# A change to a kernel

A Trainium2 kernel in raw Bass. Each change is traced through the code before it is run; then its result is given, and at the end why.

## The inputs

From the reference program:

~~~python
D_MODEL = 1024
BATCH = 1
SEQ = 1024
DEPTH = 2
GRID_W = 64
CTX_LEN = 256
CHUNK = 128
A_HEADS = 4
A_HEAD_DIM = 128
A_W = A_HEADS * A_HEAD_DIM
B_GROUPS = 4
B_GROUP_DIM = 128
B_W = B_GROUPS * B_GROUP_DIM
AB_IN = 3 * A_W + 2 * B_W
AB_OUT = A_W + B_W
C_HEADS = 16
C_KV_HEADS = 4
C_GROUP = C_HEADS // C_KV_HEADS
C_HEAD_DIM = 64
C_Q_W = C_HEADS * C_HEAD_DIM
C_KV_W = C_KV_HEADS * C_HEAD_DIM
C_IN = 2 * C_Q_W + 2 * C_KV_W
WINDOW = 128
Q_BLOCK = 128
ROPE_BASE = 10000.0
NORM_EPS = 1e-6
NEG_INF = -1e30
N_EVEN = (DEPTH + 1) // 2
N_ODD = DEPTH // 2
DEPTH_2 = 1
D_MIX = D_MODEL
ATTN_WIDTH = D_MIX // 2
HEAD_DIM = 64
N_HEADS = ATTN_WIDTH // HEAD_DIM
CONV_WIDTH = D_MIX - ATTN_WIDTH
CONV_GROUPS = CONV_WIDTH // HEAD_DIM
CONV_K = 31
D_IN = 3 * ATTN_WIDTH + N_HEADS + 2 * CONV_WIDTH
D_FF = int(math.ceil((8 * D_MODEL / 3) / 256) * 256)
N_MOD = 6
EPS = 1e-6
_drawn_inputs = setup_inputs
def setup_inputs(seed=0):
    out = dict(first_inputs(seed))
    for name, value in second_inputs(seed + 1).items():
        if name != "x":
            out[name + "_2"] = value
    return out
def setup_inputs(seed=0):
    import zlib
    import numpy as np
    out = dict(_drawn_inputs(seed))
    spreads = {}
    factors = {'ctx': 4.029,
     'norm_g': 7.674,
     'ada_b': 2.875,
     'v_norm_g': 8.0,
     'spatial_b': 8.0,
     'sink_logit': 8.0,
     'final_g': 2.745,
     'conv_b_2': 40.727,
     'conv_ln_g_2': 16.024,
     'conv_ln_b_2': 64.0,
     'mix_pre_g_2': 3.199,
     'mix_post_g_2': 10.475,
     'ffn_pre_g_2': 3.107,
     'ffn_post_g_2': 12.303,
     'ada_b_2': 3.614}
    for name, (base, spread) in spreads.items():
        noise = np.random.default_rng([zlib.crc32(name.encode()), seed]).standard_normal(out[name].shape)
        drawn = base * np.exp(spread * noise) if base else spread * noise
        out[name] = __import__('jax').numpy.asarray(drawn.astype(out[name].dtype))
    for name, factor in factors.items():
        out[name] = (out[name] * factor).astype(out[name].dtype)
    return out
~~~

## The kernel

This version passes the check below. Parts that the changes do not touch are left out, as marked.

~~~python
import math
from contextlib import ExitStack
import numpy as np
import concourse.bass as bass
from concourse import mybir
F32 = mybir.dt.float32
F32R = mybir.dt.float32r
ALU = mybir.AluOpType
ACT = mybir.ActivationFunctionType
AX = mybir.AxisListType
P = 128
D = 1024
KT = D // P
T = 1024
C = 256
HALF = 512
# ... lines 17 to 21 left out
TAPS = 31
# ... lines 23 to 32 left out
WSLOTS, RSLOTS = 8, 4
# ... lines 34 to 75 left out
def plan():
    tl, slots = [], []
    def slot(kind, src, job):
        slots.append((kind, src, job))
        return len(slots) - 1
    def lin(name, layer, group, part, ws, kts=KT, kind="lin", mid=None, last=False, h="H", **kw):
        tl.append(dict(kind=kind, name=name, layer=layer, group=group, part=part, ws=ws, kts=kts,
                       mid=mid, last=last, h=h, **kw))
    def weights(layer, group, kts=KT):
        return [slot("split", (layer, group, k), None) for k in range(kts)]
    def ev(kind, name, **kw):
        tl.append(dict(kind=kind, name=name, **kw))
    def ada_beside(*vs):
        return [(v, k, x, slot("raw", ("ada", v, k, x), None)) for v in vs for k in range(KT) for x in range(2)]
    def adav(v, n):
        ws = [slot("raw", ("ada", v, k, n), None) for k in range(KT)]
# ... lines 92 to 173 left out
    for g, p in ((0, "h0"), (1, "h0"), (0, "h1"), (0, "c"), (1, "h1"), (1, "c")):
# ... lines 175 to 180 left out
        lin(("abo", g, p), "abo", g, p, w[g], last=p != "h1", midk=7 if p == "c" else 5,
            mid={(0, "h0"): ("adac", 4, 1), (0, "h1"): ("stat", 1, "h0"), (1, "c"): ("stat", 1, "h1")}.get((g, p)))
# ... lines 183 to 194 left out
        tiles = [(v, k, x, slot("raw", ("ada", v, k, x), None)) for k in range(4 * half, 4 * half + 4) for x in range(2)]
        ev("adapool", ("adapool", v, half), ada=tiles, after=("H", "apply", 1, "c", KT - 1))
    ada_pool(6, 0)
    for p in x3:
        lin(("kv", p), "c", "kv", p, w, last=p == "c", kind="kv",
            mid=("stat", 1, "c") if p == "h0" else None)
# ... lines 201 to 206 left out
    for g in range(2):
# ... lines 208 to 212 left out
        for p in x2:
            mid = {(1, "h0"): ("adac", 5, 0), (1, "h1"): ("adac", 5, 1)}.get((g, p))
# ... lines 215 to 219 left out
            if early:
                mid = ("adac", early, None)
# ... lines 222 to 235 left out
    for p in x2:
        for g in (0, 1):
# ... lines 238 to 242 left out
            lin(("co", g, p), "co", g, p, w, last=True, midk=4,
                mid=("adac", late, None) if late else ("stat", 2, "h0"))
            if late:
                ev("adapost", ("adapost", late, None), v=late, n=None)
# ... lines 247 to 249 left out
    for name, p in (("cv", "h0"), ("cg", "h0"), ("cv", "h1"), ("cg", "h1")):
        if (name, p) == ("cv", "h1"):
# ... lines 252 to 267 stand in the diff
    for name in ("q2", "k2", "v2"):
        w = weights("b2", name)
        for p in x2:
            if (name, p) == ("v2", "h1"):
                ev("csum", "csum")
                ev("cmean", ("cmean", "x"))
            else:
                i = SPLITS.index((name, p))
                ev("conv", ("conv", i), i=i)
            lin((name, p), "b2", name, p, w, last=p == "h1", kind="tok" if name == "v2" else "lin", midk=3,
                mid=("cmean", "x") if (name, p) == ("v2", "h1") else None)
# ... lines 279 to 286 left out
    def stats(n, p, mid=False):
# ... lines 288 to 292 left out
    for g, p in ((0, "h0"), (1, "h0"), (0, "h1"), (1, "h1")):
# ... lines 294 to 300 left out
        lin(("wo", g, p), "wo", g, p, w, last=True, midk=(1, 3)[g],
            mid={(0, "h1"): ("stat", 3, "h0"), (1, "h1"): ("stat", 4, "h0")}.get((g, p)))
# ... lines 303 to 308 left out
    def hidden(ch, p, w, last=True, **kw):
        lin(("fi", ch, p), "fi", ch, p, w, last=last, **kw)
    def hidden_out(ch, p, w, last=True, gs=(0, 1)):
# ... lines 312 to 323 left out
    ws = [out_weights(0), out_weights(1)]
# ... lines 325 to 358 left out
def program(nc, a, marks, old):
    TL, SLOTS = plan()
    ctx = ExitStack()
    with ctx:
        slab = ctx.enter_context(nc.sbuf_tensor("slab", [P, 212000 // 4], F32))
        base = [None]
        def at(name, shape, dt, off):
            return nc.alloc_sbuf_tensor_at(name, [P] + shape, dt, offset=BASE + off)
        BASE = 16512
        HREG, WREG, XREG = 0, 81920, 122880
# ... lines 369 to 372 left out
        XRAW = at("XRAW", [10, D], F32, HREG)
        WH, WL = at("WH", [WSLOTS, HALF], F32R, WREG), at("WL", [WSLOTS, HALF], F32R, WREG + 16384)
# ... lines 375 to 380 stand in the diff
            t = at(name, shape, dt, o[0])
            o[0] += -(-n // 32) * 32
            return t
        TM = [small(f"TM{i}", [HALF]) for i in range(3)]
        SUM, RST = small("SUM", [HALF]), small("RST", [HALF])
# ... lines 386 to 388 left out
        ATMP = [at(f"ATMP{x}", [HALF], F32, o_) for x, o_ in enumerate((HREG + 57408, MREG + 20480, XREG + 32768))]
# ... lines 390 to 399 left out
        CS = small("CS", [KT, 4])
# ... lines 401 to 430 left out
        CA = at("CA", [4, T], F32, XREG)
# ... lines 432 to 453 left out
        OUTS = [at(f"OUTS{b}", [2048], F32, HREG + 8192 * b) for b in range(2)]
        Y = at("Y", [KT, T], F32, M)
        LR = [at(f"LR{b}", [KT, HALF], F32, (HREG + 65536, M + 16384)[b]) for b in range(2)]
        PS = ctx.enter_context(nc.psum_tensor("PS", [P, 8, HALF], F32))
# ... lines 458 to 469 left out
        def did(semaphore, *names, by=1):
            counts[semaphore.name] = counts.get(semaphore.name, 0) + by
            for n in names:
                marks[n] = (semaphore, counts[semaphore.name])
        def so_far(semaphore):
            return counts[semaphore.name]
        def upto(*name):
            return of(*name)[1]
        def of(*name):
            name = name[0] if len(name) == 1 else name
            if not old:
                return products_done, 1
            s, v = old[name]
            return semaphores[s.name], v
# ... lines 484 to 487 left out
        products_done, scalar_done = sem("products_done"), sem("scalar_done")
        vector_done, gpsimd_done = sem("vector_done"), sem("gpsimd_done")
        rows_loaded, x_loaded, tables_loaded = sem("rows_loaded"), sem("x_loaded"), sem("tables_loaded")
        late_loaded, spilled, cum_stored = sem("late_loaded"), sem("spilled"), sem("cum_stored")
        raw_loaded = [sem(f"raw_loaded{r}") for r in range(RSLOTS)]
# ... lines 493 to 576 left out
        TB = {w: {x: n for n, x in enumerate(TILES[w])} for w in "cf"}
# ... lines 578 to 583 left out
        def step_at(u, at, steps):
            z = (u - at) // 4
# ... lines 586 to 598 stand in the diff
            if e["kind"] in ("attc", "attf") or (e["kind"] == "conv" and e["i"] == -3):
                order.append((e["name"], e))
            if e["kind"] == "csum":
                order.append(("conv_over", e))
        setof, prev, lastin = {}, {}, {0: None, 1: None}
        cur, only = 0, None
        for name, e in order:
            if e["kind"] == "conv":
                setof["conv"], only = cur, 1 - cur
                prev["conv"] = [lastin[cur]]
# ... lines 609 to 635 left out
        def bank(name, b, n=HALF, p0=0, p1=P):
            return PS[p0:p1, 4 * setof[name] + b, 0:n]
        def hs(part, k, lo):
            off, n = PARTS[part]
            if part == "c":
                return (HCL if lo else HCH)[:, k, :]
            return (HXL if lo else HXH)[:, k, off:off + n]
# ... lines 643 to 675 left out
        def _(sp):
# ... lines 677 to 822 left out
            for n, (kind, src, _) in enumerate(SLOTS):
                beside(n)
# ... lines 825 to 831 stand in the diff
                if l == "ada":
                    v, n2 = g, src[3]
                    m, c0 = (a["ada_w"][v // 3], (v % 3) * D) if v < 6 else (a["ada_w_2"][0], (v - 6) * D)
                    s = [m[rows, c0 + n2 * HALF:c0 + (n2 + 1) * HALF]]
                elif l == "ab":
                    c0 = ("u", "v", "ga", "xb", "gb").index(g) * HALF
                    s = [a["w_in_ab"][0][rows, c0:c0 + HALF]]
# ... lines 839 to 842 left out
                elif l == "wo":
                    s = [a["w_o_2"][0][rows, g * HALF:(g + 1) * HALF]]
                elif l == "c":
                    c0 = 1024 if g == "kv" else (0 if g[0] == "q" else 1536) + g[1] * HALF
                    s = [a["w_in_c"][0][rows, c0:c0 + HALF]]
# ... lines 848 to 853 stand in the diff
                elif l == "fo":
                    ch, gg = g
# ... lines 856 to 859 left out
                for i, x in enumerate(s):
                    sp.dma_start(dst[:, i * wd:(i + 1) * wd], x).then_inc(raw_loaded[r], 16)
                    did(raw_loaded[r], ("raw", n), by=16)
        @block.gpsimd
# ... lines 864 to 872 stand in the diff
                    pool.wait_ge(products_done, upto("job", ("ada", 0)))
                sw = WPOS[n]
                g.tensor_scalar(WH[:, sw, 0:m], RAW[:, r, 0:m], 1.0, 0.0, ALU.mult, ALU.add).then_inc(gpsimd_done, 1)
                did(gpsimd_done, ("whi", n))
                pool.wait_ge(gpsimd_done, so_far(gpsimd_done))
                g.tensor_tensor(WL[:, sw, 0:m], RAW[:, r, 0:m], WH[:, sw, 0:m].bitcast(F32), ALU.subtract).then_inc(gpsimd_done, 1)
                did(gpsimd_done, ("w", n), ("rawfree", n))
            done = [0]
            def split_until(n):
                while done[0] < min(n, len(SLOTS)):
# ... lines 883 to 893 left out
            def ada_tile(v, k, x, n):
                acc, cond = ada_acc(v, None, x)[:, :], CS[:, k, 2:3] if v >= 6 else CS[:, k, 0:1]
                pool.wait_ge(raw_loaded[n % RSLOTS], upto("raw", n))
                if k == 0:
                    g.tensor_scalar(acc, RAW[:, n % RSLOTS, :], cond, 0.0, ALU.mult, ALU.add).then_inc(gpsimd_done, 1)
# ... lines 899 to 906 left out
            for e in TL:
                if e["kind"] == "conv":
                    ahead = sorted({x["ws"][-1] for x in TL[TL.index(e):] if x.get("ws")})
                    split_until(ahead[0] + 1)
                    for x, t_ in CONV_TAPS[slice(*CONV_SHARES.get(e["i"], (0, 0)))]:
# ... lines 912 to 918 left out
                        dst = CA[:, 3, x * HALF:(x + 1) * HALF] if t_ == TAPS - 1 else ACC3[:, x, :]
# ... lines 920 to 973 left out
        def _(pe):
            mm = nc.tensor.matmul
            def three(out, wh, wl, xh, xl, first, last, group=True):
                kw = {} if group else {"skip_group_check": True}
                mm(out, wh, xh, start=first, stop=False, **kw)
                mm(out, wh, xl, start=False, stop=False, **kw)
                return mm(out, wl, xh, start=False, stop=last, **kw)
            def stat(name, n, part):
# ... lines 982 to 984 left out
                for job_before in prev[name]:
                    pe.wait_ge(*of("free", job_before))
# ... lines 987 to 994 left out
            def conv_sums(name):
                for job_before in prev[name]:
                    pe.wait_ge(*of("free", job_before))
# ... lines 998 to 1002 left out
            def ada_sums(name, v, n):
                for job_before in prev[name]:
                    pe.wait_ge(*of("free", job_before))
                for x in range(2):
                    pe.wait_ge(*of("ada_acc", v, n, KT - 1, x))
                    for j in range(4):
                        c0 = 2 * (4 * n + j) + x if n is not None else 2 * (4 * x + j)
                        ins = mm(bank(name, 0)[:, c0:c0 + 1], ada_acc(v, n, x)[:, j * P:(j + 1) * P], ONF[:, 0:1],
# ... lines 1011 to 1020 stand in the diff
                if kind not in ("attc", "attf", "stat") and not by_bank:
                    for job_before in prev[name]:
                        pe.wait_ge(*of("free", job_before))
                if kind == "params":
                    pe.wait_ge(rows_loaded, upto("rows"))
                    for b in range(3):
                        nr = (P, 64, 124)[b]
                        ins = nc.tensor.transpose(PS[:, 0, b * P:b * P + nr], PROW[0:nr, b, :], IDF[0:nr, 0:nr])
# ... lines 1029 to 1038 left out
                elif kind == "ada":
                    pe.wait_ge(scalar_done, upto("cs"))
                    cond = 0 if e["v"] < 6 else 2
                    for i in range(16):
                        k, b = i // 2, i % 2
                        if i % 4 == 0:
                            pe.wait_ge(*of("early", e["v"], i // 4))
# ... lines 1046 to 1067 left out
                elif kind in ("lin", "tok", "kv"):
# ... lines 1069 to 1071 left out
                    for k in range(kts):
                        sw = WPOS[e["ws"][k]]
                        pe.wait_ge(gpsimd_done, upto("w", e["ws"][k]))
                        if e["h"] == "H":
                            pe.wait_ge(vector_done, upto("H", mk[0], mk[1], part, k))
                            xh, xl = hs(part, k, 0), hs(part, k, 1)
# ... lines 1078 to 1081 left out
                        if kind == "lin":
                            for j in range(4):
                                if f and by_bank:
# ... lines 1085 to 1096 stand in the diff
                                ins = three(bank(name, j, n), WH[:, sw, ws], WL[:, sw, ws], xh, xl, f, l)
                            for tb in range(n // P):
                                ts = slice(tb * P, (tb + 1) * P)
                                o_ = bank(name, 2 + tb // 2)[:, (tb % 2) * 256:(tb % 2) * 256 + 256]
                                ins = three(o_, xh[:, ts], xl[:, ts], WH[:, sw, 256:512], WL[:, sw, 256:512],
                                            f and tb % 2 == 0, l, group=False)
                        nm = []
# ... lines 1104 to 1113 stand in the diff
                            elif e["mid"][0] == "cmean":
                                conv_sums(e["mid"])
                            else:
                                stat(e["mid"], e["mid"][1], e["mid"][2])
                elif kind == "chan":
                    part, half = e["part"], e["half"]
                    pe.wait_ge(vector_done, upto("xbs", "c") if part == "c" else upto("signal", half // 2))
# ... lines 1121 to 1130 left out
                elif kind == "spat":
                    part = e["part"]
                    pe.wait_ge(vector_done, upto("small_split"))
                    for tb in range(PARTS[part][1] // P):
                        pe.wait_ge(vector_done, upto("vn", part, tb))
                        for h in range(4):
                            c_ = slice(h * P, (h + 1) * P)
# ... lines 1138 to 1141 left out
                elif kind == "dft":
                    for x, r in enumerate((e["odd"], e["odd"] + 2)):
                        for q in range(2):
                            for i in range(2):
# ... lines 1146 to 1149 left out
                                for cs in range(2):
                                    w_ = slice(cs * 256, cs * 256 + 256)
                                    for b in range(2):
                                        c0 = (2 * b + q) * 256 + cs * P
                                        dst = bank(name, 2 * x + b)[:, q * 256:q * 256 + 256]
                                        ins = three(dst, HXH[:, hk, c0:c0 + P], HXL[:, hk, c0:c0 + P],
                                                    WH[:, WPOS[n], w_], WL[:, WPOS[n], w_], i + cs == 0, i + cs == 2)
                                if q == 1:
                                    ins.then_inc(products_done, 1)
                                    did(products_done, ("used", n), ("job", name), ("dftr", r))
                elif kind == "dftc":
                    pe.wait_ge(vector_done, upto("AB", 9))
                    hc = [x[:, :, :].rearrange("p k c -> p (k c)") for x in (HCH, HCL)]
                    for kt in range(2):
                        n = e["ws"][kt]
                        pe.wait_ge(gpsimd_done, upto("w", n))
                        for cs in range(2):
                            w_ = slice(cs * 256, cs * 256 + 256)
                            for g in range(4):
# ... lines 1169 to 1184 stand in the diff
                    conv_sums(name)
                elif kind == "out":
                    off = PARTS[e["part"]][0] + e["half"] * 256
# ... lines 1188 to 1194 left out
                elif kind == "attc":
                    for job_before in prev[name]:
                        pe.wait_ge(*of("free", job_before))
                    pe.wait_ge(vector_done, upto("nsk"))
                    tiles = spread("c")
                    for u in range(max(tiles) + PV_LAG["c"] + 1):
# ... lines 1201 to 1225 left out
                        for z, ti in tiles.get(u - PV_LAG["c"], []):
# ... lines 1227 to 1229 left out
                            last = ti == tile_count(z, "c") - 1
# ... lines 1231 to 1247 left out
                elif kind == "attf":
# ... lines 1249 to 1252 left out
                    for u in range(max(tiles) + PV_LAG["f"] + 1):
# ... lines 1254 to 1274 left out
                        for z, j in tiles.get(u - PV_LAG["f"], []):
                            tb, hd, G = TB["f"][z, j], z // 2, z % 2
                            c0 = max(0, j - 4 * G) * P
                            last = j == 4 * G + 3
# ... lines 1279 to 1299 left out
        def _(act):
# ... lines 1301 to 1323 left out
            def weights_high2(z, j):
                tb, c0 = TB["f"][z, j], max(0, j - 4 * (z % 2)) * P
# ... lines 1326 to 1370 left out
            for e in TL:
# ... lines 1372 to 1431 left out
                elif kind in ("stat", "statpost"):
                    n = e["n"]
                    w = PARTS[part][1]
                    nm = ("stat", n, part)
# ... lines 1436 to 1473 left out
                elif kind == "reload":
                    n = e["n"]
                    if n == 0:
                        act.wait_ge(vector_done, upto("H", "ysplit", 0, "c", 7))
                        act.wait_ge(scalar_done, so_far(scalar_done))
                        act.dma_start(XC[:, :, :], XCD).then_inc(x_loaded, 16)
                        did(x_loaded, ("reload", n), by=16)
# ... lines 1481 to 1485 left out
                        act.wait_ge(spilled, upto("ust"))
                    act.dma_start(XX[:, :, :], XR).then_inc(x_loaded, 16)
# ... lines 1488 to 1494 stand in the diff
                        A(XX[:, 4:8, 0:HALF], PS[:, 4 * setof[name]:4 * setof[name] + 4, :], ACT.Copy).then_inc(scalar_done, 1)
                        did(scalar_done, "xb0", ("free", name))
                    elif layer == "ab" and group == "xb" and part == "h1":
                        pass
                    elif layer == "ab" and group == "xb":
# ... lines 1500 to 1503 left out
                    elif layer == "ab" and group in ("u", "gb"):
                        act.wait_ge(spilled, upto("spill", 0))
                        act.wait_ge(vector_done, upto("H", "apply", 0, "c" if part == "c" else "h1", 7))
# ... lines 1507 to 1510 left out
                        dst = XC[:, k0:k0 + 4, :] if part == "c" else XX[:, k0:k0 + 4, off:off + w]
                        A(dst, src, f).then_inc(scalar_done, 1)
                        did(scalar_done, (group, part), ("free", name))
                    elif layer == "ab" and group == "ga":
                        for j in range(4):
                            for use_before in tm_before(name, j):
                                act.wait_ge(*of("tm", use_before))
# ... lines 1518 to 1529 left out
                    elif layer == "c" and group == "kv":
                        per = 1 if part == "c" else 2
                        for j in range(2):
                            for use_before in tm_before(name, per * j):
                                act.wait_ge(*of("tm", use_before))
# ... lines 1535 to 1542 left out
                        for j in range(2):
# ... lines 1544 to 1548 left out
                            c0 = T if part == "c" else off
                            A(KS[0:64, 2 * j, c0:c0 + w], src[0:64, :], ACT.Copy).then_inc(scalar_done, 1)
                            did(scalar_done, ("khi", part, j, 0))
                            A(KS[64:P, 2 * j + 1, c0:c0 + w], src[64:P, :], ACT.Copy).then_inc(scalar_done, 1)
                            did(scalar_done, ("khi", part, j, 1))
                    elif layer == "c":
                        if group[0] == "q":
# ... lines 1556 to 1561 stand in the diff
                                    high_q(name, j - 1)
                                if j > 1:
                                    store_q(name, j - 2, 1)
                            high_q(name, 3)
                            store_q(name, 2, 1)
                            store_q(name, 3, 1)
                        else:
# ... lines 1569 to 1574 stand in the diff
                                act.dma_start(GD[:, group[1] * 4 + j, off:off + w],
                                              tm(name, j)).then_inc(stage_free[TMAT[(name, j)] % 3], 16)
                                did(stage_free[TMAT[(name, j)] % 3], ("tm", (name, j)), by=16)
                    elif layer == "b2":
                        if group == "cv":
# ... lines 1580 to 1591 stand in the diff
                            at_ = SPLITS.index(name)
# ... lines 1593 to 1598 stand in the diff
                            for j in range(4):
                                act.wait_ge(scalar_done, upto("shi", name, j))
                                act.dma_start(split_home(group, off, j, 0), SPH[j][:, :].bitcast(F32) if group != "v2" else
                                              SPH[j][:, :].bitcast(F32).rearrange("p (h n) -> p h n", n=64)).then_inc(split_stored[j], 16)
                                did(split_stored[j], ("sps", name, j), by=16)
                            if group == "v2":
                                store_low(name)
                    elif layer == "wo":
# ... lines 1607 to 1612 stand in the diff
                        ch = group
# ... lines 1614 to 1619 stand in the diff
                            act.wait_ge(vector_done, upto("av", ch, part, j))
                            at_ = FI.index((ch, part))
# ... lines 1622 to 1625 left out
                    elif layer == "fo" and e["ch"] == 0:
                        src = PS[:, 4 * setof[name]:4 * setof[name] + 4, 0:w]
# ... lines 1628 to 1780 left out
                elif kind == "out":
# ... lines 1782 to 1786 left out
                    dst = OUTS[b][:, :]
# ... lines 1788 to 1868 left out
        def _(dve):
# ... lines 1870 to 1914 left out
            for e in TL:
# ... lines 1916 to 2045 left out
                elif kind in ("lin", "tok", "kv"):
                    layer, group = e["layer"], e["group"]
# ... lines 2048 to 2110 left out
                    elif layer == "c" and group == "kv":
                        dve.wait_ge(products_done, upto("job", name))
                        per = 1 if part == "c" else 2
                        c0 = T if part == "c" else off
# ... lines 2115 to 2122 left out
                        for j in range(2):
# ... lines 2124 to 2132 left out
                            v.tensor_tensor(KS[0:64, 2 * j + 1, c0:c0 + w], src[64:P, :],
                                                KS[64:P, 2 * j + 1, c0:c0 + w].bitcast(F32), ALU.subtract).then_inc(vector_done, 1)
# ... lines 2135 to 2141 left out
                    elif layer == "b2" and group == "cg":
                        for j in range(4):
# ... lines 2144 to 2146 left out
                            v.tensor_tensor(x, x, tm(name, j, w), ALU.mult).then_inc(vector_done, 1)
                            did(vector_done, ("ug2", part), ("tm", (name, j)))
                    elif layer == "b2" and group in ("q2", "k2", "v2"):
                        at_ = SPLITS.index(name)
                        for j in range(4):
# ... lines 2152 to 2155 left out
                            if group == "q2":
                                v.scalar_tensor_tensor(SPL[j][:, :], bank(name, j), -SCALE, hi, ALU.mult,
                                                       ALU.subtract).then_inc(vector_done, 1)
                            else:
                                v.tensor_tensor(SPL[j][:, :], bank(name, j), hi, ALU.subtract).then_inc(vector_done, 1)
                            did(vector_done, ("slo", name, j), ("free", name), ("freeb", name, j))
                    elif layer == "fi":
# ... lines 2163 to 2168 stand in the diff
                            dve.wait_ge(scalar_done, upto("ahi", ch, part, j))
                            v.tensor_tensor(AHL[:, j, aslice(ch, part)], tm(name, j), AHH[:, j, aslice(ch, part)].bitcast(F32),
                                                ALU.subtract).then_inc(vector_done, 1)
                            did(vector_done, ("A", ch, part, j), ("tm", (name, j)))
                    elif layer == "fo" and e["ch"] > 0:
# ... lines 2174 to 2178 left out
                        v.tensor_tensor(y, PS[:, 4 * setof[name]:4 * setof[name] + 4, 0:w], y, ALU.add).then_inc(vector_done, 1)
                        did(vector_done, ("yadd", e["ch"], group, part),
                            ("free", name), *[("X", 5, part, group * 4 + j) for j in range(4)])
                elif kind == "spat":
# ... lines 2183 to 2185 left out
                    for h in range(4):
                        for use_before in tm_before(name, h):
                            dve.wait_ge(*of("tm", use_before))
# ... lines 2189 to 2191 left out
                        v.scalar_tensor_tensor(t_, src, col("v_norm_g", h), sb, ALU.mult, ALU.add).then_inc(vector_done, 1)
# ... lines 2193 to 2195 left out
                        v.tensor_tensor(x, x, tm(name, h, w), ALU.mult).then_inc(vector_done, 1)
# ... lines 2197 to 2261 left out
                elif kind == "resid":
# ... lines 2263 to 2266 left out
                    def scaled(k):
                        for use_before in tm_before(name, k):
                            dve.wait_ge(*of("tm", use_before))
                        v.tensor_tensor(tm(name, k, w), ys(part, k), rstd_of(n, part, w), ALU.mult).then_inc(vector_done, 1)
                        did(vector_done, ("rt", n, part, k))
                    scaled(0)
                    for k in range(KT):
# ... lines 2274 to 2277 left out
                        v.scalar_tensor_tensor(x, tm(name, k, w), CO[:, 6 if n == 3 else 7, k:k + 1], x, ALU.mult, ALU.add).then_inc(vector_done, 1)
                        did(vector_done, ("X", 4, part, k) if n == 3 else ("xfin", part, k), ("tm", (name, k)),
                            *([("free", ("stat", n, part))] if name in HOME else []))
                elif kind == "conv":
                    i = e["i"]
                    if i == -3:
                        dve.wait_ge(vector_done, upto("ug2", "h0"))
                        dve.wait_ge(vector_done, upto("upad"))
                        for job_before in prev["conv"]:
                            dve.wait_ge(*of("free", job_before))
                    if i == 0:
                        dve.wait_ge(vector_done, upto("ug2", "h1"))
                    for j, t_, x in CONV_STEPS[slice(*CONV_PARTS[i])]:
                        wc = PC[:, 256 + 4 * t_ + j:257 + 4 * t_ + j]
                        src, acc = U[:, j, x * HALF + t_:(x + 1) * HALF + t_], bank("conv", CONV_BANK[j, x])
# ... lines 2293 to 2298 stand in the diff
                            dve.wait_ge(vector_done, upto("conv", j, t_ - 1, x))
                            if t_ == TAPS - 1:
                                dve.wait_ge(spilled, upto("spill", 2))
                            dst = acc if t_ < TAPS - 1 else CA[:, j, x * HALF:(x + 1) * HALF]
                            v.scalar_tensor_tensor(dst, src, wc, acc, ALU.mult, ALU.add).then_inc(vector_done, 1)
                        did(vector_done, ("conv", j, t_, x), ("free", "conv"))
                elif kind == "csum":
                    for j in range(1, 4):
                        dve.wait_ge(vector_done, so_far(vector_done))
                        if j == 3:
                            dve.wait_ge(gpsimd_done, upto("conv", 3, TAPS - 1, 1))
                        v.tensor_tensor(CSUM[:, :], CA[:, j, :], CA[:, 0, :] if j == 1 else CSUM[:, :],
                                        ALU.add).then_inc(vector_done, 1)
                        did(vector_done, "cmean_sum")
                elif kind == "flog":
                    dve.wait_ge(products_done, upto("job", name))
# ... lines 2315 to 2321 stand in the diff
                    v.tensor_scalar(FC, FA, 0.0, None, ALU.min).then_inc(vector_done, 1)
                    did(vector_done, "fmin")
                    dve.wait_ge(scalar_done, upto("fln"))
                    v.tensor_tensor(FC, FC, FB, ALU.subtract).then_inc(vector_done, 1)
# ... lines 2326 to 2329 left out
                    v.tensor_tensor_scan(FB, FA, FC, 0.0, ALU.mult, ALU.add).then_inc(vector_done, 1)
                    did(vector_done, "cum")
                elif kind == "cmean":
                    dve.wait_ge(scalar_done, upto("cmu"))
                    for j in range(4):
                        v.tensor_tensor(CA[:, j, :], CA[:, j, :], CRST[:, :], ALU.subtract).then_inc(vector_done, 1)
                        did(vector_done, ("cc", j))
                    for j in range(1, 4):
# ... lines 2338 to 2340 left out
                        v.tensor_tensor(CSUM[:, :], CSQ[j % 2][:, :], CSQ[0][:, :] if j == 1 else CSUM[:, :],
                                        ALU.add).then_inc(vector_done, 1)
# ... lines 2343 to 2391 left out
                elif kind == "attf":
# ... lines 2393 to 2396 left out
                    def low2(z, j):
                        tb, c0 = TB["f"][z, j], max(0, j - 4 * (z % 2)) * P
# ... lines 2399 to 2460 left out
~~~

## The check

Each version is built for the chip and then run in the instruction-level simulator with its race detector on. The run must end, and the outputs must be finite and agree with the reference within bounds. A version can fail by a data race, a semaphore race, a deadlock, NaN or inf, wrong values, a read of memory that it has not written, or a refusal by the build. The simulator fills memory that was never written with NaN and refuses most reads of bytes that still belong to an earlier tile. The race detector takes semaphore waits and drains, with what follows from them, as order. Queue order serves between TensorE's matmuls and transposes, except in the row-tile case below; on another engine it does not order a compute instruction's write after an earlier compute instruction's read, whatever the distance. It also counts as data races, when nothing orders them, two engines on one PSUM bank and 32-partition quadrant, reads included; two matmuls from different row tiles of one tiling mode into one bank and quadrant; and two Pool instructions in which different Q7 cores both read or both write the same 16 partitions, the cores being counted from each operand's start partition. A wait on an engine's compute instruction covers its earlier compute instructions. Most reads of SBUF or PSUM bytes last written under another tensor's name are refused, padding included.

## Change 1, to the kernel above

~~~diff
--- before.py
+++ after.py
@@ -252,16 +252,18 @@
             for x in x2:
                 ev("xw", ("xw", x), part=x)
             ev("conv", ("conv", -3), i=-3)
+            w_f = slot("split", ("b2", "f", 0), None)
         if (name, p) == ("cg", "h1"):
             ev("spill", ("spill", 2), n=2)
-            ev("flog", "flog", ws=weights("b2", "f"))
+            ev("flog", "flog")
         w = weights("b2", name)
         if (name, p) == ("cg", "h1"):
             ev("conv", ("conv", -2), i=-2)
             ev("conv", ("conv", -1), i=-1)
         if (name, p) == ("cv", "h0"):
             ev("statpost", ("statpost", 2, "h1"), n=2, part="h1")
-        lin((name, p), "b2", name, p, w, last=True, midk=6, mid=("stat", 2, "h1") if (name, p) == ("cv", "h0") else None)
+        lin((name, p), "b2", name, p, w, last=True, midk=6,
+            mid=("stat", 2, "h1") if (name, p) == ("cv", "h0") else None, gates=w_f if (name, p) == ("cv", "h1") else None)
         if (name, p) == ("cv", "h0"):
             normed2("h1", 0, range(KT))
     ev("mask2", "mask2")
@@ -375,6 +377,7 @@
         RAW = at("RAW", [RSLOTS, HALF], F32, WREG + 32768)
         EARLY = [at("EARLY0", [16, HALF], F32, WREG), at("EARLY1", [16, HALF], F32, HREG + 40960)]
         XX, XC = at("XX", [KT, T], F32, XREG), at("XC", [KT, C], F32, XREG + 32768)
+        WFH, WFL = (at(f"WF{x}", [8 * KT], F32R, XREG + 32768 + 256 * i) for i, x in enumerate("HL"))
         o = [MREG + 32768]
         def small(name, shape, dt=F32):
             n = 4 * int(np.prod(shape))
@@ -586,13 +589,13 @@
             return z if (u - at) % 4 == 0 and 0 <= z < steps else None
         def key_blocks(z):
             return list(range(1 if z % 8 in (0, 7) else 0, 5))
-        splits = [n for n, x in enumerate(SLOTS) if x[0] == "split"]
+        splits = [n for n, x in enumerate(SLOTS) if x[0] == "split" and x[1][:2] != ("b2", "f")]
         WPOS = {n: i % WSLOTS for i, n in enumerate(splits)}
         WPREV = {n: splits[i - WSLOTS] for i, n in enumerate(splits) if i >= WSLOTS}
         order = []
         for e in TL:
             if e["kind"] in ("params", "tx", "ada", "adac", "stat", "lin", "tok", "kv", "chan", "spat", "dft",
-                             "dftc", "flog", "out", "small", "adasum", "cvarsum"):
+                             "dftc", "out", "small", "adasum", "cvarsum"):
                 order.append((e["name"], e))
                 if e.get("mid"):
                     order.append((e["mid"], e))
@@ -825,7 +828,7 @@
                 r = n % RSLOTS
                 if n >= RSLOTS:
                     sp.wait_ge(*of("rawfree", n - RSLOTS))
-                w = 8 if src[:2] == ("b2", "f") else HALF
+                w = 8 * KT if src[:2] == ("b2", "f") else HALF
                 dst = RAW[:, r, 0:w]
                 l, g, k = src[0], src[1], src[2]
                 rows = slice(k * P, (k + 1) * P)
@@ -848,6 +851,13 @@
                 elif l == "b2":
                     c0 = {"q2": 0, "k2": 512, "v2": 1024, "f": 1536, "cv": 1544, "cg": 2056}[g]
                     s = [a["w_in_2"][0][rows, c0:c0 + w]]
+                    if g == "f":
+                        with nc.allow_non_contiguous_dma(reason="eight columns"):
+                            sp.dma_start(dst.rearrange("p (k f) -> p k f", f=8),
+                                         a["w_in_2"][0].rearrange("(k p) n -> p k n", p=P)[:, :, c0:c0 + 8]
+                                         ).then_inc(raw_loaded[r], 16)
+                        did(raw_loaded[r], ("raw", n), by=16)
+                        continue
                 elif l == "fi":
                     m = a["w_ffn_in_2"][0]
                     s = [m[rows, g * 256:(g + 1) * 256], m[rows, HID + g * 256:HID + (g + 1) * 256]]
@@ -864,9 +874,15 @@
         def _(pool):
             g = nc.gpsimd
             def split(n):
-                r, w = n % RSLOTS, n % WSLOTS
-                m = 8 if SLOTS[n][1][:2] == ("b2", "f") else HALF
+                r, m = n % RSLOTS, HALF
                 pool.wait_ge(raw_loaded[n % RSLOTS], upto("raw", n))
+                if SLOTS[n][1][:2] == ("b2", "f"):
+                    g.tensor_scalar(WFH[:, :], RAW[:, r, 0:8 * KT], 1.0, 0.0, ALU.mult, ALU.add).then_inc(gpsimd_done, 1)
+                    did(gpsimd_done, ("whi", n))
+                    pool.wait_ge(gpsimd_done, upto("whi", n))
+                    g.tensor_tensor(WFL[:, :], RAW[:, r, 0:8 * KT], WFH[:, :].bitcast(F32), ALU.subtract).then_inc(gpsimd_done, 1)
+                    did(gpsimd_done, ("w", n), ("rawfree", n))
+                    return
                 if n in WPREV:
                     pool.wait_ge(products_done, upto("used", WPREV[n]))
                 else:
@@ -1011,10 +1027,23 @@
                                  start=True, stop=True)
                 ins.then_inc(products_done, 1)
                 did(products_done, ("job", name))
+            def gate_logits(k, n):
+                if k == 0:
+                    pe.wait_ge(gpsimd_done, upto("w", n))
+                    for job_before in prev["conv"]:
+                        pe.wait_ge(*of("free", job_before))
+                c_ = slice(8 * k, 8 * k + 8)
+                for b, p in enumerate(("h0", "h1")):
+                    pe.wait_ge(vector_done, upto("H", "apply", 2, p, k))
+                    ins = three(bank("conv", 2 + b, p1=8), WFH[:, c_], WFL[:, c_],
+                                hs(p, k, 0), hs(p, k, 1), k == 0, k == KT - 1)
+                if k == KT - 1:
+                    ins.then_inc(products_done, 1)
+                    did(products_done, ("job", "flog"))
             for e in TL:
                 kind, name = e["kind"], e["name"]
                 if kind in ("sum", "apply", "coef", "spill", "abload", "ysplit", "reload", "statpost", "conv",
-                            "hload", "xw", "resid", "adav", "adapost", "attc_pre", "signal", "abfetch", "csum", "cmean", "cvar", "adapool", "mask2"):
+                            "hload", "xw", "resid", "adav", "adapost", "attc_pre", "signal", "abfetch", "csum", "cmean", "cvar", "adapool", "mask2", "flog"):
                     continue
                 part = e.get("part")
                 by_bank = kind in ("lin", "tok") and prev[name] and BANKWISE(prev[name][0])
@@ -1085,12 +1114,18 @@
                                     pe.wait_ge(*of("freeb", prev[name][0], j))
                                 ws = slice(j * P, (j + 1) * P)
                                 ins = three(bank(name, j, n), WH[:, sw, ws], WL[:, sw, ws], xh, xl, f, l)
+                                if l and j < 3:
+                                    ins.then_inc(products_done, 1)
+                                    did(products_done, ("jobb", name, j))
                         elif kind == "tok":
                             for tb in range(n // P):
                                 if f and by_bank:
                                     pe.wait_ge(*of("freeb", prev[name][0], tb))
                                 ts = slice(tb * P, (tb + 1) * P)
                                 ins = three(bank(name, tb), xh[:, ts], xl[:, ts], WH[:, sw, :], WL[:, sw, :], f, l)
+                                if l and tb < n // P - 1:
+                                    ins.then_inc(products_done, 1)
+                                    did(products_done, ("jobb", name, tb))
                         else:
                             for j in range(2):
                                 ws = slice(j * P, (j + 1) * P)
@@ -1104,10 +1139,12 @@
                         if e["last"]:
                             nm.append(("used", e["ws"][k]))
                         if l:
-                            nm.append(("job", name))
+                            nm += [("job", name), ("jobb", name, 3)]
                         if nm:
                             ins.then_inc(products_done, 1)
                             did(products_done, *nm)
+                        if e.get("gates") is not None:
+                            gate_logits(k, e["gates"])
                         if e["mid"] and k == e.get("midk", 5):
                             if e["mid"][0] == "adac":
                                 ada_sums(e["mid"], e["mid"][1], e["mid"][2])
@@ -1169,16 +1206,6 @@
                                 c0 = kt * D + g * 256 + cs * P
                                 ins = three(bank(name, g, C), hc[0][:, c0:c0 + P], hc[1][:, c0:c0 + P],
                                             WH[:, WPOS[n], w_], WL[:, WPOS[n], w_], kt + cs == 0, kt + cs == 2)
-                        ins.then_inc(products_done, 1)
-                        did(products_done, ("used", n), ("job", name))
-                elif kind == "flog":
-                    for k in range(KT):
-                        n = e["ws"][k]
-                        pe.wait_ge(gpsimd_done, upto("w", n))
-                        for b, p in enumerate(("h0", "h1")):
-                            pe.wait_ge(vector_done, upto("H", "apply", 2, p, k))
-                            ins = three(bank(name, b, p1=8), WH[:, WPOS[n], 0:8], WL[:, WPOS[n], 0:8],
-                                        hs(p, k, 0), hs(p, k, 1), k == 0, k == KT - 1)
                         ins.then_inc(products_done, 1)
                         did(products_done, ("used", n), ("job", name))
                 elif kind == "cvarsum":
@@ -1488,7 +1515,9 @@
                     did(x_loaded, ("reload", n), by=16)
                 elif kind in ("lin", "tok", "kv"):
                     layer, group = e["layer"], e["group"]
-                    act.wait_ge(products_done, upto("job", name))
+                    by_bank = layer in ("b2", "wo", "fi") or (layer == "c" and group[0] in "qg")
+                    if not by_bank:
+                        act.wait_ge(products_done, upto("job", name))
                     off, w = PARTS[part]
                     if layer == "ab" and group == "xb" and part == "h0":
                         act.wait_ge(spilled, upto("spill", 0))
@@ -1556,6 +1585,7 @@
                             for j in range(4):
                                 for use_before in tm_before(name, 2 * j):
                                     act.wait_ge(*of("tm", use_before))
+                                act.wait_ge(products_done, upto("jobb", name, j))
                                 A(tm(name, 2 * j), bank(name, j), ACT.Copy, scale=-SCALE).then_inc(scalar_done, 1)
                                 did(scalar_done, ("kf", name, j), ("free", name))
                                 if j:
@@ -1569,6 +1599,7 @@
                             for j in range(4):
                                 for use_before in tm_before(name, j):
                                     act.wait_ge(*of("tm", use_before))
+                                act.wait_ge(products_done, upto("jobb", name, j))
                                 A(tm(name, j), bank(name, j), ACT.Silu).then_inc(scalar_done, 1)
                                 did(scalar_done, ("gs", name, j), ("free", name))
                                 act.wait_ge(scalar_done, so_far(scalar_done))
@@ -1580,12 +1611,14 @@
                             if part == "h0":
                                 act.wait_ge(vector_done, upto("upad"))
                             for j in range(4):
+                                act.wait_ge(products_done, upto("jobb", name, j))
                                 A(U[:, j, 30 + off:30 + off + w], bank(name, j, w), ACT.Copy).then_inc(scalar_done, 1)
                                 did(scalar_done, ("uv", part), ("free", name), ("freeb", name, j))
                         elif group == "cg":
                             for j in range(4):
                                 for use_before in tm_before(name, j):
                                     act.wait_ge(*of("tm", use_before))
+                                act.wait_ge(products_done, upto("jobb", name, j))
                                 A(tm(name, j, w), bank(name, j, w), ACT.Sigmoid).then_inc(scalar_done, 1)
                                 did(scalar_done, ("gasilu", name, j), ("free", name), ("freeb", name, j))
                         else:
@@ -1593,6 +1626,7 @@
                             for j in range(4):
                                 if at_:
                                     act.wait_ge(split_stored[j], upto("sps", SPLITS[at_ - 1], j))
+                                act.wait_ge(products_done, upto("jobb", name, j))
                                 A(SPH[j][:, :], bank(name, j), ACT.Copy,
                                   scale=-SCALE if group == "q2" else 1.0).then_inc(scalar_done, 1)
                                 did(scalar_done, ("shi", name, j))
@@ -1607,6 +1641,7 @@
                         if group == 0 and part == "h0":
                             act.wait_ge(vector_done, upto("H", "hload", 2, "h1", 7))
                         for j in range(4):
+                            act.wait_ge(products_done, upto("jobb", name, j))
                             A(Y[:, group * 4 + j, off:off + w], bank(name, j), ACT.Copy).then_inc(scalar_done, 1)
                             did(scalar_done, ("X", 3, part, group * 4 + j), ("free", name), ("freeb", name, j))
                     elif layer == "fi":
@@ -1614,6 +1649,7 @@
                         for j in range(2):
                             for use_before in tm_before(name, j):
                                 act.wait_ge(*of("tm", use_before))
+                            act.wait_ge(products_done, upto("jobb", name, j))
                             A(tm(name, j), bank(name, j), ACT.Silu).then_inc(scalar_done, 1)
                             did(scalar_done, ("gsl", ch, part, j))
                         for j in range(2):
@@ -2163,6 +2199,7 @@
                         ch = group
                         for j in range(2):
                             dve.wait_ge(scalar_done, upto("gsl", ch, part, j))
+                            dve.wait_ge(products_done, upto("jobb", name, 2 + j))
                             v.tensor_tensor(tm(name, j), bank(name, 2 + j), tm(name, j), ALU.mult).then_inc(vector_done, 1)
                             did(vector_done, ("av", ch, part, j), ("free", name))
                         for j in range(2):
@@ -2293,6 +2330,8 @@
                         if t_ == 0:
                             if j == 2:
                                 dve.wait_ge(vector_done, upto("conv", x, TAPS - 1, 0))
+                            elif x:
+                                dve.wait_ge(vector_done, upto("free", "flog"))
                             v.tensor_scalar(acc, src, wc, col("conv_b_2", j), ALU.mult,
                                             ALU.add).then_inc(vector_done, 1)
                         else:
@@ -2315,7 +2354,7 @@
                     dve.wait_ge(vector_done, so_far(vector_done))
                     FA, FB, FC = (x[0:8, :] for x in FL)
                     dve.wait_ge(rows_loaded, upto("rows"))
-                    src = PS[0:8, 4 * setof[name]:4 * setof[name] + 2, :].rearrange("p b n -> p (b n)")
+                    src = PS[0:8, 4 * setof["conv"] + 2:4 * setof["conv"] + 4, :].rearrange("p b n -> p (b n)")
                     v.tensor_scalar(FA, src, SM[0:8, 48:49], None, ALU.add).then_inc(vector_done, 1)
                     did(vector_done, "fz", ("free", name))
                     dve.wait_ge(vector_done, so_far(vector_done))
~~~

### Trace

1. The hunks, in order.
 - Plan: the eight `("b2","f",k)` slots and the `ws` of `flog` become one slot `w_f`, made just before the weights of `("cv","h1")`. That `lin` carries `gates=w_f`.
 - Memory: `WFH`, `WFL`, [128, 64] F32R, at XREG+32768 and XREG+33024.
 - Maps: `splits` drops the f slot, and `order` drops `flog`.
 - SP: one DMA of [128, 8, 8] floats into RAW.
 - Pool: a separate branch in `split`.
 - PE: `gate_logits` into banks 2 and 3 of the conv set; new marks `jobb`; the `flog` branch goes.
 - ACT and DVE: waits on `jobb` replace the whole-job wait for b2, wo, fi, and c's q and g.
 - DVE: conv with x = 1 waits on `("free","flog")`, and flog reads conv banks 2 and 3.

2. Slot bookkeeping. The f slot is not in `WPOS` or `WPREV`, and nothing looks it up there: `split(n)` returns before `n in WPREV`, and PE indexes `WFH`. The other splits recount, with position i % 8 and predecessor i−8, so the eight weights of (cv,h1) follow the eight of (cg,h0). Both loading and `rawfree` stay on n % 4, and the new branch marks `("rawfree", n)` on the second Pool read, which covers the first. `w_f` is evaluated only in the (cv,h1) trip, after its assignment.

3. The load. The source is `rearrange("(k p) n -> p k n")[:, :, 1536:1544]`, 128 × 8 × 8, and the destination RAW[:, r, 0:64] viewed as p k f. Partitions are dim 0 on the SBUF side and the later dims stay within 64 floats. There are 1024 runs of 32 bytes, 64 per engine over 16 engines, far under the 65,535 descriptors that the Trainium skill allows per engine. Column k*8+f holds w[k*128+p, 1536+f], and `slice(8*k, 8*k+8)` picks exactly K-tile k. The unused `s` covers columns 1536 to 1600 of 2568, in bounds. `continue` skips the ordinary DMA, so the increment is 16 once.

4. Pool split. `WFH` is written in full (64 columns), then `pool.wait_ge(gpsimd_done, upto("whi", n))`, then WFL = RAW − WFH. Both names are fully written before PE waits `upto("w", n)`. GpSimd touches SBUF only.

5. Who else owns XREG+32768? Of the placements printed, the 512 bytes are XC[:, 0, 0:128] and the head of `ATMP2`; XX ends at XREG+32768 and CA at XREG+16384. Does Pool order its write after their readers? `adapool` carries `after=("H","apply",1,"c",KT-1)`, the context normalisation reading XC, and later work runs over `x2` only. For PE reads of these bytes: before the f slot Pool splits the eight slots of (cg,h0), each waiting `upto("used", WPREV[n])`, the eight slots of (cv,h0). The last wait means that PE has finished (cv,h0), after every `co` line with its `adac` mids. So printed readers are closed. The placement of `ACC3`, and whether an ada accumulator lands there later, is in lines left out.

6. Deadlock over the slot? At conv −3, Pool computes `ahead[0]`, the last weight of (cv,h1), and splits through it, f included, before its taps. Those splits need (cg,h0) used, which PE reaches without Pool's taps. PE at gate k = 0 then waits `w` and the frees of `prev["conv"]`, an earlier job in the order. H apply 2 for h0 and h1 was traced before (cv,h1). DVE waits `("job","flog")` after PE has passed (cv,h1), and nothing there waits for DVE's flog. No cycle.

7. PSUM for the gates. PE writes partitions 0 to 7 of banks 2 and 3 while DVE's conv −3 may be working in the same set. Is it in those banks? Parts i < 0 wait only for `ug2` h0; `if i == 0` brings in h1. So x = 0 is what conv −3 to −1 can use. `CONV_BANK` is left out. What shows is that j = 2 reuses the bank of (x, 0), and that the new wait sits on j < 2 with x = 1; with banks 2 and 3 for x = 1 the accesses are disjoint. Nothing printed contradicts that.

8. First and last gate trips: k = 0 has start at both banks, so `first_mm` clears bits only in those two banks' quadrant 0. The interleaved lin groups lie in the other set, since `only = 1 - cur`. At k = 7 the last matmul increments `("job","flog")`, covering both banks. DVE reads after it, marks `("free","flog")`, and conv (j, t = 0, x = 1) waits for that mark. The removed PE branch waited for weights, H and the frees of its own set; all three have replacements in `gate_logits`.

9. Without flog in `order`, (cg,h1) follows (cv,h1) in its set. If BANKWISE holds, PE waits `freeb` of (cv,h1), which ACT marks for each j; otherwise `free`. Both marks exist.

10. `jobb` marks. On the last k, j = 0, 1, 2 each increment `products_done` on their own third matmul, and j = 3 gets `nm += [("job", name), ("jobb", name, 3)]`. No instruction gets two increments. For `tok` v2, n//P = 4, so indices 0 to 3 exist. MATMULs complete in program order by the Trainium skill, so one counter remains monotone.

11. Consumers. ACT's q, g, cv, cg, q2/k2/v2, wo and fi reads each gain a `jobb` wait just before the PSUM read. "kv" begins with k and keeps `job`. In fi DVE formerly leaned on `gsl`, which implied the whole job; `dve.wait_ge(products_done, upto("jobb", name, 2 + j))` restores it for banks 2 and 3. For q2/k2/v2, DVE reads bank j, which ACT released after jobb j; its own waits (2152–2155) are left out, but `hi` requires ACT's copy. PE meanwhile writes only banks above j, so no bank is shared.

12. Does an early ACT write hit what PE still reads? Only j+1..3 of the last k remain, reading WH, WL and H. ACT writes TM, U, SPH, Y, SQ and AHH there. Y in the M region follows jobb 0 of (wo,0,h0), which covers all earlier PE reads. Suspicion closed.

13. Weighing: no fault found in printed lines. The riskiest new accesses are the Pool writes to WFH/WFL over old XC bytes, closed by `pool.wait_ge(products_done, upto("used", WPREV[n]))` in the preceding splits, and the gate banks beside conv −3, closed by x = 1 staying out of parts below 0. Left-out placements keep a race or a stale-name read possible. The forecast is a pass.

Verdict before the run: it passes the check (chance of passing: 77 in 100).

### Result

The version passed the check. It also gave the right result on a Trainium2 chip.

## Why change 1 passed

A near version deadlocked:

~~~text
DeadlockException: Deadlock detected!
simulate(): machine quiescent with 19 timeline(s) still parked — deadlock:
  core 0 I-1136: parked on SemWait { wait: SyncWait { sync_type: semaphore, id: 103, ant_name: Some("gpsimd_done"), wait_mode: sem_ge_imm, wait_value: Some(736), wait_reg: None }, receive_overhead_ns: 0 }
  core 0 I-13218: parked on SemWait { wait: SyncWait { sync_type: semaphore, id: 103, ant_name: Some("gpsimd_done"), wait_mode: sem_ge_imm, wait_value: Some(736), wait_reg: None }, receive_overhead_ns: 12 }
[cut]
~~~

From that version to this one:

~~~diff
--- before.py
+++ after.py
@@ -378,4 +378,5 @@
         EARLY = [at("EARLY0", [16, HALF], F32, WREG), at("EARLY1", [16, HALF], F32, HREG + 40960)]
         XX, XC = at("XX", [KT, T], F32, XREG), at("XC", [KT, C], F32, XREG + 32768)
+        WFH, WFL = (at(f"WF{x}", [8 * KT], F32R, XREG + 32768 + 256 * i) for i, x in enumerate("HL"))
         o = [MREG + 32768]
         def small(name, shape, dt=F32):
@@ -589,5 +590,5 @@
         def key_blocks(z):
             return list(range(1 if z % 8 in (0, 7) else 0, 5))
-        splits = [n for n, x in enumerate(SLOTS) if x[0] == "split"]
+        splits = [n for n, x in enumerate(SLOTS) if x[0] == "split" and x[1][:2] != ("b2", "f")]
         WPOS = {n: i % WSLOTS for i, n in enumerate(splits)}
         WPREV = {n: splits[i - WSLOTS] for i, n in enumerate(splits) if i >= WSLOTS}
@@ -874,7 +875,13 @@
             g = nc.gpsimd
             def split(n):
-                r, w = n % RSLOTS, n % WSLOTS
-                m = 8 * KT if SLOTS[n][1][:2] == ("b2", "f") else HALF
+                r, m = n % RSLOTS, HALF
                 pool.wait_ge(raw_loaded[n % RSLOTS], upto("raw", n))
+                if SLOTS[n][1][:2] == ("b2", "f"):
+                    g.tensor_scalar(WFH[:, :], RAW[:, r, 0:8 * KT], 1.0, 0.0, ALU.mult, ALU.add).then_inc(gpsimd_done, 1)
+                    did(gpsimd_done, ("whi", n))
+                    pool.wait_ge(gpsimd_done, upto("whi", n))
+                    g.tensor_tensor(WFL[:, :], RAW[:, r, 0:8 * KT], WFH[:, :].bitcast(F32), ALU.subtract).then_inc(gpsimd_done, 1)
+                    did(gpsimd_done, ("w", n), ("rawfree", n))
+                    return
                 if n in WPREV:
                     pool.wait_ge(products_done, upto("used", WPREV[n]))
@@ -1029,9 +1036,9 @@
                 for b, p in enumerate(("h0", "h1")):
                     pe.wait_ge(vector_done, upto("H", "apply", 2, p, k))
-                    ins = three(bank("conv", 2 + b, p1=8), WH[:, WPOS[n], c_], WL[:, WPOS[n], c_],
+                    ins = three(bank("conv", 2 + b, p1=8), WFH[:, c_], WFL[:, c_],
                                 hs(p, k, 0), hs(p, k, 1), k == 0, k == KT - 1)
                 if k == KT - 1:
                     ins.then_inc(products_done, 1)
-                    did(products_done, ("used", n), ("job", "flog"))
+                    did(products_done, ("job", "flog"))
             for e in TL:
                 kind, name = e["kind"], e["name"]
~~~

The place where it could most easily have broken is the weight ring, which has `WSLOTS` = 8 places. `w_f` is made just before the eight weights of `("cv","h1")`, so ring accounting would see nine consecutive splits for one matmul job. The line that keeps it right is the filter in `splits`, `x[1][:2] != ("b2", "f")`, with `WFH`/`WFL` as a home outside the ring and the early `return` in `split`.

In the near version f sat in `splits`, so the eighth weight of `("cv","h1")` had `WPREV` = f. Pool waited for `("used", n)` of f before splitting that weight. PE marks that only in `gate_logits` at `k == KT - 1`, which follows the products of k = 7, and those need the eighth weight's `("w", ...)`. Each waits for the other.

The message shows I-1136 and I-13218 parked on `gpsimd_done` >= 736. It does not name the engines; likely the missing increment is that eighth split, with PE among the waiters. Queue-order waits in the code decide the case; the message confirms a quiescent deadlock. In this version the eight weights wait only for the eight of `("cg","h0")`, which PE finishes earlier.

The trace in hindsight. Steps 2 and 6 decided it: f is outside `WPREV`, and "No cycle". They never count the nine splits against eight places.

False:
- Step 5, "later work runs over `x2` only": `kv` runs over `x3`, the context included, and stands in the plan after `ada_pool(6, 0)`.
- Step 7, "wait only for `ug2` h0": `i == -3` also waits for `upad` and the `prev["conv"]` frees.
- Step 8, "conv (j, t = 0, x = 1) waits": j == 2 takes the other branch.
- Step 11, "only banks above j": PE may also write a later job into banks freed through `freeb`.
- Step 12, "Only j+1..3": gate k = 7 also follows, reading `WFH`/`WFL`.

Step 7 guessed `CONV_BANK`; step 5 left `ACC3` open. The simulator and chip runs show no failure from either.

To carry over. When a slot consumed across a whole job joins a reuse ring, count the splits from it to the job's last weight against the ring's places, and check that its release does not come after a product needing the split that waits for it.
